# A change to a kernel

A Trainium2 kernel in raw Bass for eight cores. Each change is traced through the code before it is run; then its result is given, and at the end why.

## The inputs

From the reference program:

~~~python
D_MODEL = 1024
BATCH = 1
SEQ = 1024
DEPTH = 1
CHUNK = 64
Q_BLOCK = 128
HEAD_DIM = 64
NORM_EPS = 1e-6
DA_HEADS = 4
DA_QK_WIDTH = DA_HEADS * 2 * HEAD_DIM
DA_V_WIDTH = DA_HEADS * 2 * HEAD_DIM
SW_HEADS = 8
SW_KV_HEADS = 2
SW_WINDOW = 128
SW_PREV_CHUNKS = SW_WINDOW // CHUNK - 1
SW_Q_WIDTH = SW_HEADS * HEAD_DIM
SW_KV_WIDTH = SW_KV_HEADS * HEAD_DIM
SSM_INNER = D_MODEL
SSM_HEAD_DIM = 64
SSM_HEADS = SSM_INNER // SSM_HEAD_DIM
SSM_GROUPS = 2
SSM_STATE = 128
SSM_CONV = 4
SSM_CONV_DIM = SSM_INNER + 2 * SSM_GROUPS * SSM_STATE
MLP_HIDDEN = 4 * D_MODEL
N_BRANCHES = 3
IN_SPLITS = (DA_QK_WIDTH, DA_QK_WIDTH, DA_V_WIDTH,
             SW_Q_WIDTH, SW_KV_WIDTH, SW_KV_WIDTH,
             SSM_INNER, SSM_CONV_DIM, SSM_HEADS,
             N_BRANCHES * D_MODEL)
D_IN_PROJ = sum(IN_SPLITS)
BRANCH_WIDTHS = (DA_V_WIDTH, SW_Q_WIDTH, SSM_INNER)
BRANCH_IN = sum(BRANCH_WIDTHS)
N_ALIBI_HEADS = SW_HEADS + DA_HEADS
SW_SLOPES = ALIBI_SLOPES[:SW_HEADS]
~~~

The reference program's inputs, by name, type and shape, before any split over the cores:

~~~text
x: float32 [1, 1024, 1024]
c: float32 [1, 1024]
ada_w: float32 [1, 1024, 6144]
ada_b: float32 [1, 6144]
norm_mix_g: float32 [1, 1024]
w_in: float32 [1, 1024, 7952]
da_lambda_q1: float32 [1, 64]
da_lambda_k1: float32 [1, 64]
da_lambda_q2: float32 [1, 64]
da_lambda_k2: float32 [1, 64]
da_subln_g: float32 [1, 128]
sw_sinks: float32 [1, 8]
ssm_conv_w: float32 [1, 4, 1536]
ssm_conv_b: float32 [1, 1536]
ssm_dt_bias: float32 [1, 16]
ssm_A_log: float32 [1, 16]
ssm_D: float32 [1, 16]
ssm_norm_g: float32 [1, 1024]
w_branch: float32 [1, 2048, 1024]
w_out: float32 [1, 1024, 1024]
norm_mlp_g: float32 [1, 1024]
w_mlp1: float32 [1, 1024, 4096]
w_mlp2: float32 [1, 4096, 1024]
final_norm_g: float32 [1024]
~~~

## The kernel

This version passes the check below. Parts that the changes do not touch are left out, as marked.

~~~python
from contextlib import ExitStack
import numpy as np
import concourse.bass as bass
from concourse import mybir
F32 = mybir.dt.float32
F32R = mybir.dt.float32r
ALU = mybir.AluOpType
ACT = mybir.ActivationFunctionType
AX = mybir.AxisListType
CORES = 8
P = 128
T = 1024
D = 1024
KT = D // P
NB = T // P
OWN = T - P
HALF = 512
EPS = 1e-6
HD = 64
DA_HEADS = 4
# ... lines 21 to 25 left out
TAPS = 4
LAM_INIT = 0.8 - 0.6 * 1.0
DA_OUT = 1.0 - LAM_INIT
SCALE = HD ** -0.5
NEG = -1.0e30
CW = P + TAPS
# ... lines 32 to 52 left out
UNITS = [u for _, us in JOB_UNITS for u in us]
_at = UNITS.index("out00")
UNITS[_at:_at + 8] = [f"out{h}{2 * part + i}" for part in range(2) for h in range(2) for i in range(2)]
UNIT = {u: n for n, u in enumerate(UNITS)}
UNITS_OF = {name: [UNIT[u] for u in us] for name, us in JOB_UNITS}
LAST_UNIT = {}
for _j, _name in enumerate(JOBS):
    LAST_UNIT[_name] = max([UNIT[u] for _, us in JOB_UNITS[:_j + 1] for u in us])
N_UNITS = len(UNITS)
RAW = 4
MORE_RAW = 6
RAW_STAGES = [(0, RAW), ((UNIT["gate_a00"] + RAW) // RAW * RAW, RAW + 3)]
RAW_STAGES.append((RAW_STAGES[1][0] + 2 * RAW_STAGES[1][1], RAW + MORE_RAW))
RAW_SLOT, RAW_LOAD = [], []
for _n in range(N_UNITS):
    _from, _count = [stage for stage in RAW_STAGES if stage[0] <= _n][-1]
    RAW_SLOT.append((_n - _from) % _count)
    RAW_LOAD.append(RAW_SLOT.count(RAW_SLOT[-1]))
SPLIT = 5
WHOLE = [UNIT[u] for name, us in JOB_UNITS if name in ("branch_a0", "branch_a1") for u in us]
SPLIT_UNITS = [n for n in range(N_UNITS) if n not in WHOLE]
SPLIT_COUNT = [sum(m not in WHOLE for m in range(n + 1)) for n in range(N_UNITS)]
ADA_SUMS = [(s, h) for s in range(2, 6) for h in range(2)]
ADA_PIECES = 4
ADA_RING = 4
MIX_PIECES = 2 * KT
MIX_BUFFERS = 8
# ... lines 80 to 93 stand in the diff
_c = {True: 0, False: 0}
for _n in range(N_UNITS):
    _c[lo_on_pool(_n)] += _n not in WHOLE
    LO_COUNT.append(_c[lo_on_pool(_n)])
C_GMIX, C_GMLP, C_GSSM = 0, 8, 16
# ... lines 99 to 110 left out
K_ID, K_TRI, K_LOW, K_SUM, K_ALL = 0, P, 2 * P, 3 * P, 3 * P + HEADS
CHANNEL_TILES = 16
class Steps:
    def __init__(self, eng, sem):
        self.eng, self.sem, self.k = eng, sem, 0
    def mark(self, ins):
        ins.then_inc(self.sem, 1)
        self.k += 1
    def settle(self):
        self.eng.wait_ge(self.sem, self.k)
def build(nc, x_in, x_own_in, mix_in, ada_in, w_in, dt_in, par_in, con_in, da_tab, sw_tab, lam_in, fin_in, out):
    with ExitStack() as ctx:
        def sb(name, shape, dt=F32):
            return ctx.enter_context(nc.sbuf_tensor(name, shape, dt))
        h_hi = sb("h_hi", [P, KT, T], F32R)
        h_lo = sb("h_lo", [P, KT, T], F32R)
# ... lines 127 to 129 left out
        area = sb("area", [P, 8, T])
        ring = sb("ring", [P, ADA_RING, T])
        gates = sb("gates", [P, 3, T])
        maps = sb("maps", [P, 3, T])
# ... lines 134 to 136 left out
        bias = sb("bias", [P, T])
# ... lines 138 to 143 left out
        ones = sb("ones", [P, P])
        eps = sb("eps", [P, 1])
        dt_shift = sb("dt_shift", [P, 1])
        mod = sb("mod", [P, MODS])
        a_mix = sb("a_mix", [P, KT])
        a_mlp = sb("a_mlp", [P, KT])
# ... lines 150 to 155 left out
        mxp = sb("mxp", [P, 4])
# ... lines 157 to 159 left out
        sums = sb("sums", [P, 8])
        id_ = con[:, K_ID:K_ID + P]
# ... lines 162 to 167 left out
        dtm = maps[:, 2, :].rearrange("p (n x) -> p n x", n=8)
        ssm_state = bias
        a_tiles = bias[:, 0:HALF]
        tok, xd, btok = (2, 3), (4, 5), (6, 7)
        raw_units = [raw[:, n] for n in range(RAW)] + [area[:, 0], area[:, 1], area[:, 2], swb[:], maps[:, 0], maps[:, 1]]
        residual_rows, gate_mix_rows, gate_mlp_rows = area[:, 6, :], area[:, 7, :], ybuf[:]
# ... lines 174 to 179 stand in the diff
        st0, ms = st[:, 0:HALF], st[:, HALF:T]
        mix_columns = ms[:, 3 * P:3 * P + 2 * KT]
        mod_columns = ms[:, 2 * P:2 * P + MODS]
        rstd = tr[:]
        x1_rstd = st[:, 0:P]
        square_sums = acc[1][:].rearrange("p (c x) -> p c x", c=NB)
        squares = [maps[:, 0], maps[:, 1], xtok[:]]
        partial_sums = [maps[:, 2], gates[:, 2]]
        w_dt = ybuf[:, HALF:HALF + 2 * KT * HEADS].rearrange("p (k h) -> p k h", k=KT)
        dt_shift_sum = st[:, HALF - 1:HALF]
        mix_buffers = [swb[:], bias[:], gates[:, 0], gates[:, 1]] + [ring[:, n] for n in range(ADA_RING)]
        S = {}
        for name in """par_in id_in con_in lam_in wdt_in x_in0 x_in1 x_in2 x_in3 x_in4 x_in5 x_in6 x_in7
            mix_in0 mix_in1 mix_in2 mix_in3 mix_in4 mix_in5 mix_in6 mix_in7 raw_in0 raw_in1 raw_in2 raw_in3
            raw_in4 raw_in5 raw_in6 raw_in7 raw_in8 raw_in9
            ada_in0 ada_in1 ada_in2 ada_in3 sw_tab_in da_tab_in x_own_in fin_in out_saved
            hi_ready lo_pool lo_dve unit_done v_done turn_done acc_free0 acc_free1
            dve_own ready lam_dots lam_exps sq_ready sq_used sq_sum sq_fed root_ready root_inverted root_spread x_scaled root_loaded
# ... lines 198 to 200 left out
            csb_ready l_masked l_exp m_ready g_ready ydiag_done yoff_done y_part y_gated y_sq y_root y_ready mod_rest
# ... lines 202 to 205 left out
            x1_ready x1_sq x1_ms x1_root x1_turned x2_scaled x2_hi x2_lo rows_spread rows_taken
            hid_ready hid_turned hid_hi hid_lo f_ready f_sq f_ms f_root f_gained f_inverted f_out f_out_act""".split():
            S[name] = ctx.enter_context(nc.semaphore(name))
        x_in_s = [S[f"x_in{n}"] for n in range(KT)]
        mix_s = [S[f"mix_in{n}"] for n in range(MIX_BUFFERS)]
        raw_s = [S[f"raw_in{n}"] for n in range(RAW + MORE_RAW)]
        ada_s = [S[f"ada_in{n}"] for n in range(ADA_RING)]
# ... lines 213 to 218 stand in the diff
            return raw_units[RAW_SLOT[n]]
        def raw_loaded(n):
            return raw_s[RAW_SLOT[n]], 16 * RAW_LOAD[n]
        def lo_ready(n):
            return (S["lo_pool"] if lo_on_pool(n) else S["lo_dve"]), LO_COUNT[n]
        def job_done(name):
            if name in ("v0", "v2"):
                return S["v_done"], int(name[1]) // 2 + 1
            if UNITS_OF[name]:
                return S["unit_done"], LAST_UNIT[name] + 1
            return S["turn_done"], 1 + sum(not UNITS_OF[j] and j[0] != "v" for j in JOBS[:JOB[name]])
        def freed(name):
            return acc_free[JOB[name] % 2], JOB[name] // 2 + 1
        def result(name):
            return acc[JOB[name] % 2]
# ... lines 234 to 239 left out
        def x1_tile(ap, k):
            return ap[:, k, 3 * P:4 * P]
# ... lines 242 to 245 left out
        def _(sp):
# ... lines 247 to 250 left out
            def ada_piece(p):
                slot = p % ADA_RING
                if p < ADA_RING:
                    sp.wait_ge(S["mix_fed"], MIX_PIECES - ADA_RING + p + 1)
                elif slot == ADA_PIECES - 1:
                    sp.wait_ge(S["ada_cols"], p // ADA_PIECES)
                else:
                    sp.wait_ge(S["ada_step"], p - ADA_RING + 2)
                sp.dma_start(ring[:, slot, :], ada_in[p]).then_inc(ada_s[slot], 16)
            def x_tiles(ks):
                for k in ks:
# ... lines 262 to 271 left out
                    weights(q // 4)
                if q == 7:
                    sp.dma_start(con[:, P:K_ALL], con_in[:, P:K_ALL]).then_inc(S["con_in"], 16)
                    sp.dma_start(ybuf[:, HALF:HALF + 2 * KT * HEADS], dt_in).then_inc(S["wdt_in"], 16)
# ... lines 276 to 283 stand in the diff
                elif raw_before(n) is not None:
                    sp.wait_ge(*lo_ready(raw_before(n)))
                else:
                    sp.wait_ge(*((S["scored"], 2), (S["scored"], 4), (S["scored"], 6), (S["pv_done"], 2),
                                 (S["da_turned"], 2), (S["da_turned"], 3))[RAW_SLOT[n] - RAW])
                sp.dma_start(raw_unit(n), w_in[n]).then_inc(raw_loaded(n)[0], 16)
                if n == UNIT["z10"]:
                    sp.wait_ge(S["x_scaled"], 2 * KT)
                    sp.dma_start(maps[:, 0:2, :].rearrange("p a t -> p (a t)"), sw_tab).then_inc(S["sw_tab_in"], 16)
                for _ in range(due.get(n, 0)):
                    ada_piece(piece)
                    piece += 1
# ... lines 296 to 299 left out
        def _(pool):
            def lo(n):
                pool.wait_ge(S["hi_ready"], SPLIT_COUNT[n])
                pool.tensor_tensor(w_lo[:, split_slot(n)], raw_unit(n), w_hi[:, split_slot(n)].bitcast(F32), ALU.subtract
                                   ).then_inc(S["lo_pool"], 1)
# ... lines 305 to 308 left out
        def _(pe):
# ... lines 310 to 312 left out
            def buffer_free(name):
                if JOB[name] >= 2:
                    pe.wait_ge(*freed(JOBS[JOB[name] - 2]))
# ... lines 316 to 358 left out
            def ada_columns(n, dst):
                pe.wait_ge(S["ada_sum"], ADA_PIECES * (n + 1))
# ... lines 361 to 386 left out
            def square_round(i, src):
                for c in range(NB):
                    if c % 4 == 0:
                        pe.wait_ge(*((S["sq_used"], 3 + i) if i < 2 else (S["sq_sum"], 1 + c // 4)))
                    mm = pe.matmul(square_sums[:, c], src[:, c * P:(c + 1) * P], ones[:], start=i == 0 and c % 4 == 0,
# ... lines 392 to 398 left out
            pe.wait_ge(S["root_inverted"], 1)
            pe.wait_ge(S["id_in"], 16)
            for c in range(NB):
                mm = pe.matmul(tr[:, c * P:(c + 1) * P], rms[:, 2, c:c + 1].to_broadcast([P, P]), id_, start=True, stop=True)
                if c % 4 == 3:
# ... lines 404 to 409 stand in the diff
            def turn(i):
                pe.wait_ge(*freed(f"conv{i}"))
                if i:
                    pe.wait_ge(S["tok_ready"], i)
                for c in range(NB):
                    mm = pe.transpose(tr[:, c * P:(c + 1) * P], area[:, i % 2, c * P:(c + 1) * P], id_)
                mm.then_inc(S["turned"], 1)
            def state(i):
# ... lines 418 to 424 left out
                for c in range(NB - 1):
                    blk = slice(c * P, (c + 1) * P)
                    mm = pe.matmul(st[:, (i % 4) * P:(i % 4 + 1) * P], area[:, btok[g], blk], area[:, xd[i % 2], blk],
# ... lines 428 to 558 left out
            pe.wait_ge(*freed("swq"))
            pe.wait_ge(*freed("swkv"))
# ... lines 561 to 566 left out
            pe.wait_ge(*freed("q"))
# ... lines 568 to 584 left out
            def sw_scores(r):
                pe.wait_ge(*freed("turn_swqk"))
# ... lines 587 to 611 left out
            def da_scores(h):
                pe.wait_ge(*freed("turn_q"))
                pe.wait_ge(*freed(f"k{h}"))
# ... lines 615 to 627 left out
            def values(j):
                name, first = f"v{j}", j % 2 == 0
                units = UNITS_OF["v1" if j < 2 else "v3"]
                buffer_free(name)
                for c in range(2):
                    blk = slice((2 * j + c) * P, (2 * j + c + 1) * P)
# ... lines 634 to 651 left out
            def da_turn(h):
                pe.wait_ge(S["weighted"], h + 1)
                pe.wait_ge(S["biased"], 2 * DA_HEADS if h else 2 * DA_HEADS - 2)
# ... lines 655 to 659 left out
            def da_attend(h):
                pe.wait_ge(S["da_turned_sb"], h + 1)
                pe.wait_ge(S["biased"], 2 * DA_HEADS - 1)
                pe.wait_ge(*freed("v2"))
                pe.wait_ge(*freed("v3"))
# ... lines 665 to 670 left out
            def both(hi, lo, count):
                pe.wait_ge(S[hi], count)
                pe.wait_ge(S[lo], count)
# ... lines 674 to 677 left out
            pe.wait_ge(S["mod_rest"], 1)
# ... lines 679 to 708 left out
            pe.wait_ge(*freed("turn_y"))
# ... lines 710 to 713 left out
            pe.wait_ge(*freed("turn_sw"))
            rows_job("branch_b0", o_tile, 4)
# ... lines 716 to 718 left out
            pe.wait_ge(*freed("turn_da"))
# ... lines 720 to 730 left out
            rows_job("out0", merged_tile, 0, merged_ready, range(0, 2))
            merged_turn(1)
            rows_job("out1", merged_tile, 0, merged_ready, range(0, 2))
            rows_job("out0", merged_tile, 0, merged_ready, range(2, 4))
            rows_job("out1", merged_tile, 0, merged_ready, range(2, 4))
            def last_gate_rows(ks):
                for k in ks:
                    mm = pe.matmul(tr[:, k * P:(k + 1) * P], mod[:, 40 + k:41 + k].to_broadcast([P, P]), id_, start=True, stop=True)
                return mm
            buffer_free("turn_x1")
            for j in range(KT):
                pe.wait_ge(S["x1_ready"], j // 4 + 1)
                mm = pe.transpose(result("turn_x1")[:, j * P:(j + 1) * P], residual_rows[:, j * P:(j + 1) * P], id_)
                if j % 4 == 3:
                    mm.then_inc(S["x1_turned"], 1)
                if j == 3:
                    pe.wait_ge(S["merged_lo"], 2)
                    last_gate_rows(range(0, 5))
            pe.wait_ge(S["root_inverted"], 2)
            pe.wait_ge(S["o_clipped"], 2)
# ... lines 751 to 757 stand in the diff
                    pe.wait_ge(S["hid_hi"], j - 1)
                    pe.wait_ge(S["hid_lo"], j - 1)
                elif j == 0:
                    pe.wait_ge(S["rows_taken"], 1)
                for i in range(4):
                    at = (j % 2) * HALF + i * P
                    mm = pe.transpose(tr[:, at:at + P], ring[:, 0, at:at + P], id_)
                mm.then_inc(S["hid_turned"], 1)
            for j in range(8):
                rows_job(f"up{j}", x1_tile, 0, x1_ready if j == 0 else None)
# ... lines 768 to 777 left out
        def _(act):
            split = [0]
            def hi(n):
                act.wait_ge(*raw_loaded(n))
                if SPLIT_COUNT[n] > SPLIT:
                    act.wait_ge(S["unit_done"], SPLIT_UNITS[SPLIT_COUNT[n] - SPLIT - 1] + 1)
                act.activation(w_hi[:, split_slot(n)], raw_unit(n), ACT.Copy).then_inc(S["hi_ready"], 1)
            def hi_to(name, done=None):
                stop = LAST_UNIT[name] + 1 if done is None else UNITS_OF[name][0] + done
                while split[0] < min(stop + SPLIT - 1, N_UNITS):
                    if split[0] not in WHOLE:
                        hi(split[0])
                    split[0] += 1
            def take(name, dst, width, func):
                hi_to(name)
                act.wait_ge(*job_done(name))
                act.activation(dst, result(name)[:, 0:width], func).then_inc(freed(name)[0], 1)
            def root(dst, src, width, signal):
                act.activation(dst, src, ACT.Sqrt, bias=eps[:, 0:1], scale=1.0 / width).then_inc(signal, 1)
            act.wait_ge(S["ready"], 2)
            act.activation(sums[:, 0:1], eps[:, 0:1], ACT.Sqrt).then_inc(S["root_loaded"], 1)
            def root_of_sum(dst, second, squared, first_ready, signal):
                act.wait_ge(*squared)
                act.wait_ge(*first_ready)
                act.activation(dst, second, ACT.Sqrt, bias=sums[:, 2:3], scale=1.0 / D).then_inc(signal, 1)
# ... lines 803 to 808 left out
            def mix_taken(j):
# ... lines 810 to 812 left out
                act.activation(xtok[:, (j % 4) * 2 * P:(j % 4 + 1) * 2 * P], st[:, (j % 2) * 2 * P:(j % 2 + 1) * 2 * P], ACT.Copy
                               ).then_inc(S["mix_rows"], 1)
            def next_hi():
                hi(split[0])
                split[0] += 1
# ... lines 818 to 820 left out
            next_hi()
            def window_hi(k):
                for n in range(2):
                    half = slice(n * HALF, (n + 1) * HALF)
                    act.wait_ge(S["x_scaled"], 2 * k + n + 1)
                    act.activation(h_hi[:, k, half], area[:, k, half], ACT.Identity, bias=mod[:, k:k + 1]
                                   ).then_inc(S["h_hi_ready"], 1)
# ... lines 828 to 837 stand in the diff
            def conv_par(i, n):
                at = C_CONV + i * (TAPS + 1) + n
                return par[:, at:at + 1]
            def tap(i):
                name = f"conv{i}"
                if i:
                    hi_to(name)
# ... lines 845 to 851 left out
                act.activation(area[:, i % 2, :], result(name)[:], ACT.Identity, bias=conv_par(i, 4), scale=conv_par(i, 3)
                               ).then_inc(S["tap_done"], 1)
            def silu(i):
                act.wait_ge(S["turned"], i + 1)
                if i < GROUPS:
                    act.activation(area[:, btok[i], :], tr[:], ACT.Silu).then_inc(S["tok_ready"], 1)
                else:
# ... lines 859 to 862 left out
                    act.activation(xtok[:, j * P:(j + 1) * P], tr[:, OWN:T], ACT.Silu).then_inc(S["tok_ready"], 1)
            def own_b(g):
                act.wait_ge(*freed(f"conv{g}"))
                act.activation(b_own[:, g * P:(g + 1) * P], area[:, g, OWN:T], ACT.Silu).then_inc(S["b_own_ready"], 1)
            def save_state(g):
                act.wait_ge(S["state_done"], 4 * g + 4)
                act.activation(ssm_state[:, g * HALF:(g + 1) * HALF], st0, ACT.Copy).then_inc(S["state_saved"], 1)
# ... lines 870 to 872 left out
            act.activation(dt_shift[:], dt_shift_sum, ACT.Copy).then_inc(S["dt_shift_taken"], 1)
            act.wait_ge(S["dt_shift_taken"], 1)
            act.activation(area[:, 4, :], tr[:], ACT.Identity, bias=dt_shift[:, 0:1]).then_inc(S["dt_saved"], 1)
# ... lines 876 to 887 left out
            act.activation(dtm[:, 6, 0:HEADS], st[:, 2 * P:2 * P + HEADS], ACT.Exp).then_inc(S["cs_exps"], 1)
# ... lines 889 to 905 left out
            for g in range(GROUPS):
                act.activation(c_own[:, g * P:(g + 1) * P], result("C")[:, g * CW + TAPS:(g + 1) * CW], ACT.Identity,
                               bias=conv_par(10 + g, 4), scale=conv_par(10 + g, 3)).then_inc(S["c_tapped"], 1)
# ... lines 909 to 912 left out
            act.wait_ge(*freed("C"))
# ... lines 914 to 923 left out
            act.activation(blocks_of(swb[:, HALF + 2 * P:T]), rows[:, :, P:2 * P], ACT.Copy).then_inc(freed("swkv")[0], 1)
            take("q", area[:, 1, 0:HALF], HALF, ACT.Copy)
            save_state(1)
            def decay_within(g):
                act.wait_ge(S["l_masked"], g + 1)
                for r in range(GH):
                    h = g * GH + r
                    tile = area[:, 4 + g, r * P:(r + 1) * P]
                    last = act.activation(tile, tile, ACT.Exp, bias=dtm[:, 6, HEADS + h:HEADS + h + 1])
                last.then_inc(S["l_exp"], 1)
            decay_within(0)
            take("turn_swqk", swb[:, 0:HALF + 2 * P], HALF + 2 * P, ACT.Copy)
            take("k0", area[:, 0, :], T, ACT.Copy)
            decay_within(1)
            take("turn_q", qda[:], HALF, ACT.Copy)
# ... lines 939 to 941 left out
            take("k1", area[:, 1, :], T, ACT.Copy)
            gate("c", 1)
            take("k2", area[:, 2, :], T, ACT.Copy)
            gate("b", 0)
            hi_to("k3")
            act.wait_ge(S["y_gated"], 2)
            for g in range(GROUPS):
                cols = slice(g * HALF, (g + 1) * HALF)
# ... lines 950 to 956 stand in the diff
                for i in range(4):
                    s = 4 * r + i
                    p = maps[:, r, i * 2 * P:(i + 1) * 2 * P]
                    act.activation(p, p, ACT.Exp, bias=swm[:, 1, s:s + 1], scale=SCALE, accum_out=swm[:, 3, s:s + 1])
                act.activation(swm[:, 4, 4 * r:4 * r + 4], swm[:, 2, 4 * r:4 * r + 4], ACT.Exp).then_inc(S["sw_exped"], 1)
            def sw_piece(r):
                act.wait_ge(S["sw_turned"], r + 1)
                act.activation(area[:, 6 + r, :], tr[:], ACT.Copy).then_inc(S["sw_turned_sb"], 1)
            def turned_y():
                act.wait_ge(*job_done("turn_y"))
                for j in range(8):
                    act.activation(o_tile(h_hi, 8 + j), result("turn_y")[:, j * P:(j + 1) * P], ACT.Identity,
                                   scale=par[:, C_GSSM + j:C_GSSM + j + 1]).then_inc(S["o_hi_c"], 1)
            def turned_sw():
                act.wait_ge(*job_done("turn_sw"))
                act.activation(h_hi[:, 2:4, 0:2 * P], result("turn_sw")[:, 0:HALF].rearrange("p (a c) -> p a c", a=2), ACT.Copy
                               ).then_inc(S["o_hi_b"], 1)
            def da_exp(h):
                for m in range(2):
                    act.wait_ge(S["negmax"], 2 * h + m + 1)
# ... lines 977 to 990 stand in the diff
            turned_y()
            values(1)
            sw_piece(1)
            act.wait_ge(S["sw_out"], 2)
            act.activation(swb[:, 0:HALF], st0, ACT.Copy).then_inc(S["sw_copied"], 1)
# ... lines 996 to 1002 left out
            hi_to("gate_a0", 2)
            turned_map(0)
            hi_to("gate_a0")
            da_exp(3)
            hi_to("gate_a1", 2)
# ... lines 1008 to 1013 left out
            act.activation(sums[:, 0:1], eps[:, 0:1], ACT.Sqrt).then_inc(S["root_loaded"], 1)
# ... lines 1015 to 1017 left out
            act.activation(bias[:, 0:HALF], xtok[:, 0:HALF], ACT.Square).then_inc(S["o_sq"], 1)
            act.activation(bias[:, HALF:T], xtok[:, HALF:T], ACT.Square, scale=2.0 ** -30).then_inc(S["o_sq"], 1)
            hi_to("branch_c0")
            hi_to("branch_c1", 2)
            act.wait_ge(S["o_root"], 1)
            root(rms[:, 1, 0:DA_HEADS], rms[:, 0, 0:DA_HEADS], P, S["o_rooted"])
            hi_to("branch_c1")
            act.dma_start(residual_rows, x_own_in).then_inc(S["x_own_in"], 16)
            hi_to("branch_b0", 1)
            act.wait_ge(*job_done("turn_da"))
            act.activation(a_tiles, result("turn_da")[:, 0:HALF], ACT.Identity, scale=a_da[:, 0:1]
                           ).then_inc(freed("turn_da")[0], 1)
            hi_to("branch_a1")
            four = lambda ap: ap.rearrange("p (a c) -> p a c", a=4)
            for h in range(2):
                tiles, cols = slice(4 * h, 4 * h + 4), slice(h * HALF, (h + 1) * HALF)
                act.wait_ge(S["merged_turned"], h + 1)
                act.activation(h_hi[:, tiles, 2 * P:3 * P], four(tr[:, cols]), ACT.Copy).then_inc(S["merged_hi"], 1)
                if h == 0:
                    take("rows_mix", gate_mix_rows, T, ACT.Copy)
# ... lines 1038 to 1061 stand in the diff
                act.wait_ge(S["hid_turned"], j + 1)
                act.activation(h_hi[:, j, HALF:T], tr[:, (j % 2) * HALF:(j % 2 + 1) * HALF], ACT.Copy).then_inc(S["hid_hi"], 1)
            for j in range(8):
                take(f"up{j}", ring[:, 0, (j % 2) * HALF:(j % 2 + 1) * HALF], HALF, ACT.Relu)
                if j:
                    hidden_hi(j - 1)
            hi_to("down0", 4)
            hidden_hi(7)
            hi_to("down0")
            hi_to("down1")
            act.wait_ge(S["root_loaded"], 2)
            for h in range(2):
                cols = slice(h * HALF, (h + 1) * HALF)
                act.wait_ge(S["f_ready"], h + 1)
                act.activation(bias[:, cols], residual_rows[:, cols], ACT.Square, accum_out=sums[:, h:h + 1]).then_inc(S["f_sq"], 1)
            root_of_sum(sums[:, 3:4], sums[:, 1:2], (S["f_sq"], 2), (S["f_ms"], 1), S["f_root"])
            act.wait_ge(S["f_inverted"], 1)
            first = area[:, 3, 0:HALF]
            act.activation(first, first, ACT.Identity, scale=sums[:, 4:5]).then_inc(S["f_out_act"], 1)
            act.wait_ge(S["f_out_act"], 1)
            act.dma_start(out[:, 0:HALF], first).then_inc(S["out_saved"], 16)
        @block.vector
        def _(dve):
            own = Steps(dve, S["dve_own"])
            tt, stt, ts = dve.tensor_tensor, dve.scalar_tensor_tensor, dve.tensor_scalar
# ... lines 1087 to 1089 left out
            def lo(n):
                dve.wait_ge(S["hi_ready"], SPLIT_COUNT[n])
                tt(w_lo[:, split_slot(n)], raw_unit(n), w_hi[:, split_slot(n)].bitcast(F32), ALU.subtract
                   ).then_inc(S["lo_dve"], 1)
            def lo_to(name, done=None):
                stop = min((LAST_UNIT[name] + 1 if done is None else UNITS_OF[name][0] + done) + SPLIT - 1, N_UNITS)
                for n in range(split[0], stop):
                    if not lo_on_pool(n) and n not in WHOLE:
                        lo(n)
                split[0] = max(split[0], stop)
            dve.memset(ones[:], 1.0).then_inc(S["ready"], 1)
            dve.memset(eps[:], EPS).then_inc(S["ready"], 1)
            def sum_squares(out, parts, tiles, half=slice(0, T), signal="sq_used"):
                dve.wait_ge(S["sq_ready"], tiles)
                return tt(out[:, half], parts[0][:, half], parts[1][:, half], ALU.add).then_inc(S[signal], 1)
# ... lines 1105 to 1115 left out
            dve.reciprocal(rms[:, 2, :], rms[:, 1, :]).then_inc(S["root_inverted"], 1)
# ... lines 1117 to 1120 left out
            def ada_sum(piece, loaded, i, before, start=0):
                first, second = piece[:, 0:HALF], piece[:, HALF:T]
                dve.wait_ge(*loaded)
                if i == start:
                    ts(first, first, c_sb[:, 2 * i:2 * i + 1], None, ALU.mult).then_inc(S["ada_step"], 1)
                else:
                    dve.wait_ge(S["ada_sum"], summed[0])
                    stt(out=first, in0=first, scalar=c_sb[:, 2 * i:2 * i + 1], in1=before[:, HALF:T],
                        op0=ALU.mult, op1=ALU.add).then_inc(S["ada_step"], 1)
# ... lines 1130 to 1133 left out
            def ada_piece(p):
                slot = p % ADA_RING
                ada_sum(ring[:, slot], (ada_s[slot], 16 * (p // ADA_RING) + 16), p % ADA_PIECES, ring[:, (p - 1) % ADA_RING])
            piece = [0]
            def ada_after(name):
                for _ in range(ADA_AFTER[name]):
                    ada_piece(piece[0])
                    piece[0] += 1
            def mix_gain(j):
                tiles = lambda ap: ap.rearrange("p (a b) -> p a b", a=2)[:, :, j:j + 1]
                dve.wait_ge(S["mix_cols"], j + 1)
                tt(tiles(mod[:, 0:2 * KT]), tiles(mix_columns), tiles(par[:, C_ADAB:C_ADAB + 2 * KT]), ALU.add
                   ).then_inc(S["mix_taken"], 1)
                dve.wait_ge(S["mix_taken"], j + 1)
                stt(out=a_mix[:, j:j + 1], in0=mod[:, KT + j:KT + j + 1], scalar=1.0, in1=par[:, C_GMIX + j:C_GMIX + j + 1],
                    op0=ALU.add, op1=ALU.mult).then_inc(S["mix_gain"], 1)
            def x_scaled(k):
                dve.wait_ge(S["mix_gain"], k + 1)
                for n in range(2):
                    half = slice(n * HALF, (n + 1) * HALF)
                    dve.wait_ge(S["root_spread"], n + 1)
                    stt(out=area[:, k, half], in0=area[:, k, half], scalar=a_mix[:, k:k + 1], in1=rstd[:, half],
                        op0=ALU.mult, op1=ALU.mult).then_inc(S["x_scaled"], 1)
            def h_low(k):
                for n in range(2):
                    half = slice(n * HALF, (n + 1) * HALF)
                    dve.wait_ge(S["h_hi_ready"], 2 * k + n + 1)
# ... lines 1161 to 1171 stand in the diff
                return par[:, at:at + 1]
            def conv(i):
                name = f"conv{i}"
                psum, dst = result(name), area[:, i % 2, :]
                dve.wait_ge(*job_done(name))
                edge = of(psum[:, 0:OWN], P)[:, :, P - TAPS + 1:P]
                tt(edge, edge, valid[:, 0:NB - 1].unsqueeze(2).to_broadcast([P, NB - 1, TAPS - 1]), ALU.mult
                   ).then_inc(S["edge_done"], 1)
                dve.wait_ge(S["tap_done"], i + 1)
                for s in range(1, TAPS):
                    step = stt(out=dst[:, s:T], in0=psum[:, 0:T - s], scalar=conv_par(i, TAPS - 1 - s), in1=dst[:, s:T],
                               op0=ALU.mult, op1=ALU.add)
                    if s < TAPS - 1:
                        own.mark(step)
                        own.settle()
                step.then_inc(freed(name)[0], 1)
            def dt_x(j):
# ... lines 1189 to 1193 left out
                tt(heads(area[:, xd[j % 2], 0:OWN]), heads(area[:, tok[j % 2], 0:OWN]),
                   weight.unsqueeze(3).to_broadcast([P, NB - 1, 2, HD]), ALU.mult).then_inc(S["xd_ready"], 1)
# ... lines 1196 to 1200 left out
            for q in range(2):
                v = ybuf[:, 2 * q * HD:2 * (q + 1) * HD]
                dve.tensor_tensor_reduce(ybuf[:, (4 + q) * HD:(5 + q) * HD], v[:, 0:HD], v[:, HD:2 * HD], 1.0, 0.0,
                                         ALU.mult, ALU.add, lam[:, q:q + 1]).then_inc(S["lam_dots"], 1)
# ... lines 1205 to 1222 left out
            own.settle()
            own.mark(tt(s2, s_, s_, ALU.mult))
            own.settle()
            own.mark(ts(q_, s2, 1.0 / 15, None, ALU.mult))
            for odd in (13, 11, 9, 7, 5, 3):
                own.settle()
                own.mark(stt(out=q_, in0=q_, scalar=1.0 / odd, in1=s2, op0=ALU.add, op1=ALU.mult))
            own.settle()
            own.mark(stt(out=q_, in0=q_, scalar=1.0, in1=s_, op0=ALU.add, op1=ALU.mult))
            own.mark(ts(dtm[:, 3, :], dtm[:, 3, :], 0.0, None, ALU.max))
            own.settle()
            own.mark(stt(out=q_, in0=q_, scalar=2.0, in1=dtm[:, 3, :], op0=ALU.mult, op1=ALU.add))
            own.settle()
            dt_ = dtm[:, 4, :]
            own.mark(tt(heads(dt_), heads(q_), valid.unsqueeze(2).to_broadcast([P, NB, HEADS]), ALU.mult))
            own.settle()
# ... lines 1239 to 1251 stand in the diff
            conv(5)
            dt_x(2)
            ada_after("conv5")
            dt_x(3)
            conv(6)
            ada_after("conv6")
            conv(7)
            dt_x(4)
            ada_after("conv7")
            dve.wait_ge(*job_done("C"))
            c_psum = of(result("C")[:, 0:GROUPS * CW], CW)
            edge = c_psum[:, :, 0:TAPS]
            tt(edge, edge, valid[:, NB - 2:NB - 1].unsqueeze(2).to_broadcast([P, GROUPS, TAPS]), ALU.mult
               ).then_inc(S["edge_done"], 1)
            dve.wait_ge(S["c_tapped"], GROUPS)
            for s in range(1, TAPS):
                for g in range(GROUPS):
                    dst = c_own[:, g * P:(g + 1) * P]
                    step = stt(out=dst, in0=c_psum[:, g, TAPS - s:CW - s], scalar=conv_par(10 + g, TAPS - 1 - s), in1=dst,
# ... lines 1271 to 1275 left out
            step.then_inc(freed("C")[0], 1)
# ... lines 1277 to 1297 left out
            def weigh_decays(g):
                dve.wait_ge(S["l_exp"], g + 1)
                dve.wait_ge(S["g_ready"], 1)
                tt(of(area[:, 4 + g, :], P), of(area[:, 4 + g, :], P),
                   ms[:, g * P:(g + 1) * P].unsqueeze(1).to_broadcast([P, GH, P]), ALU.mult).then_inc(S["m_ready"], 1)
            def gather_y(g):
                cols = slice(g * HALF, (g + 1) * HALF)
# ... lines 1305 to 1310 left out
                tt(y, y, tr[:, cols], ALU.add).then_inc(S["y_part"], 1)
# ... lines 1312 to 1314 left out
                tt(ybuf[:, cols], ybuf[:, cols], y, ALU.mult).then_inc(S["y_gated"], 1)
# ... lines 1316 to 1335 left out
            for g in range(GROUPS):
                cols = slice(g * HALF, (g + 1) * HALF)
                ts(ybuf[:, cols], ybuf[:, cols], sums[:, 4 + g:5 + g], None, ALU.mult).then_inc(S["y_ready"], 1)
            def sw_soften(r):
# ... lines 1340 to 1342 left out
                tt(maps[:, r, :], (tr, st)[r][:], maps[:, r, :], ALU.add).then_inc(S["sw_biased"], 1)
# ... lines 1344 to 1349 left out
                tt(swm[:, 2, now], swm[:, 1, now], negsink[:, now], ALU.subtract).then_inc(S["sw_negmax"], 1)
            def sw_weigh(r):
# ... lines 1352 to 1358 left out
                tt(p, p, swm[:, 5, now].unsqueeze(2).to_broadcast([P, 4, 2 * P]), ALU.mult).then_inc(S["sw_weighted"], 1)
            lo_to("k3")
            dve.wait_ge(S["ada_cols"], len(ADA_SUMS))
            tt(mod[:, 2 * KT:MODS], mod_columns[:, 2 * KT:MODS], par[:, C_ADAB + 2 * KT:C_ADAB + MODS], ALU.add
               ).then_inc(S["mod_rest"], 1)
            dve.wait_ge(S["mod_rest"], 1)
# ... lines 1365 to 1369 left out
            def turned_y():
                for j in range(8):
                    dve.wait_ge(S["o_hi_c"], 4 * (j // 4) + 4)
                    step = stt(out=o_tile(h_lo, 8 + j), in0=result("turn_y")[:, j * P:(j + 1) * P],
                               scalar=par[:, C_GSSM + j:C_GSSM + j + 1], in1=o_tile(h_hi, 8 + j).bitcast(F32),
                               op0=ALU.mult, op1=ALU.subtract)
                step.then_inc(freed("turn_y")[0], 1)
            pairs = lambda ap: ap.rearrange("p (a c) -> p a c", a=2)
            def turned_sw():
                dve.wait_ge(S["o_hi_b"], 1)
                tt(h_lo[:, 2:4, 0:2 * P], pairs(result("turn_sw")[:, 0:HALF]), h_hi[:, 2:4, 0:2 * P].bitcast(F32), ALU.subtract
                   ).then_inc(freed("turn_sw")[0], 1)
            def da_bias(h, m):
# ... lines 1383 to 1394 stand in the diff
                if not biased:
                    da_biases(h)
                dve.wait_ge(S["exped"], 2 * h + 2)
                own.mark(dve.reciprocal(rc[:], sm[:]))
                own.settle()
                own.mark(ts(xtok[:], xtok[:], rc[:, 1:2], lam[:, 5:6], ALU.mult, ALU.mult))
                own.settle()
                stt(out=softmax_map[h], in0=softmax_map[h], scalar=rc[:, 0:1], in1=xtok[:], op0=ALU.mult, op1=ALU.add
                    ).then_inc(S["weighted"], 1)
                dve.wait_ge(S["weighted"], h + 1)
            def gated(b, h):
# ... lines 1406 to 1412 stand in the diff
                dve.wait_ge(*freed(name))
                if b != "c":
                    step = tt(merged, branch_gate["c"][:, cols] if b == "b" else merged, gate, ALU.add)
                    if b == "a":
                        step.then_inc(S["merged"], 1)
                    else:
                        own.mark(step)
                        own.settle()
            turned_y()
            lo_to("v1")
            lo_to("gate_b1")
# ... lines 1424 to 1426 left out
            lo_to("v3")
            da_weigh(2)
            lo_to("gate_a0", 1)
# ... lines 1430 to 1435 left out
            dve.wait_ge(S["pv_done"], DA_HEADS)
            ts(tight, st0, 2.0 ** 60, -2.0 ** 60, ALU.min, ALU.max).then_inc(S["o_clipped"], 1)
            ts(wide, st0, 2.0 ** 70, -2.0 ** 70, ALU.min, ALU.max).then_inc(S["o_clipped"], 1)
# ... lines 1439 to 1455 left out
            tt(s1, few, sq2, ALU.add).then_inc(S["o_root"], 1)
# ... lines 1457 to 1464 left out
            tt(of(tight, P), of(wide, P), fac.unsqueeze(2).to_broadcast([P, DA_HEADS, P]), ALU.mult).then_inc(S["o_ready"], 1)
# ... lines 1466 to 1472 left out
            for h in range(2):
                tiles, cols = slice(4 * h, 4 * h + 4), slice(h * HALF, (h + 1) * HALF)
                dve.wait_ge(S["merged_hi"], h + 1)
                tt(h_lo[:, tiles, 2 * P:3 * P], four(tr[:, cols]), h_hi[:, tiles, 2 * P:3 * P].bitcast(F32), ALU.subtract
                   ).then_inc(S["merged_lo"], 1)
                if h == 0:
                    lo_to("branch_a1")
            def residual(name, h, gate_rows, spare, signal):
                cols = slice(h * HALF, (h + 1) * HALF)
                dve.wait_ge(*job_done(name))
                tt(spare[:, cols], result(name)[:, 0:HALF], gate_rows[:, cols], ALU.mult).then_inc(freed(name)[0], 1)
                dve.wait_ge(*freed(name))
                tt(residual_rows[:, cols], residual_rows[:, cols], spare[:, cols], ALU.add).then_inc(signal, 1)
            dve.wait_ge(*freed("rows_mix"))
            dve.wait_ge(S["x_own_in"], 16)
            def first_mean(sum_, squared, signal):
                dve.wait_ge(squared, 1)
# ... lines 1490 to 1528 stand in the diff
                   ).then_inc(S["hid_lo"], 1)
            for j in range(8):
                name, cols = f"up{j}", slice((j % 2) * HALF, (j % 2 + 1) * HALF)
                lo_to(name)
                dve.wait_ge(*freed(name))
                tt(ring[:, 0, cols], ring[:, 0, cols], ring[:, 0, cols], ALU.mult).then_inc(S["hid_ready"], 1)
                if j:
                    hidden_lo(j - 1)
            lo_to("down0", 4)
            hidden_lo(7)
            dve.wait_ge(S["rows_taken"], 1)
            lo_to("down0")
            residual("down0", 0, gate_mlp_rows, maps[:, 2, :], S["f_ready"])
            lo_to("down1")
            first_mean(sums[:, 0:1], S["f_sq"], S["f_ms"])
            dve.wait_ge(S["fin_in"], 16)
            dve.wait_ge(S["f_ready"], 1)
            tt(area[:, 3, 0:HALF], residual_rows[:, 0:HALF], ring[:, 1, 0:HALF], ALU.mult).then_inc(S["f_gained"], 1)
# ... lines 1547 to 1549 left out
            dve.reciprocal(sums[:, 4:5], sums[:, 3:4]).then_inc(S["f_inverted"], 1)
# ... lines 1551 to 1561 left out
def shape_constants(core):
# ... lines 1563 to 1570 left out
    first = (CORES - 1 - core) * P
# ... lines 1572 to 1585 left out
def kernel(**inputs):
# ... lines 1587 to 1589 left out
    cols = lambda v: v.reshape(-1, P).T
# ... lines 1591 to 1642 left out
    maps = []
    for core in range(CORES):
        con, da_tab, sw_tab, valid = shape_constants(core)
# ... lines 1646 to 1662 left out
~~~

## The check

Each version is built for the chip and then run in the instruction-level simulator with its race detector on. The run must end, and the outputs must be finite and agree with the reference within bounds. A version can fail by a data race, a semaphore race, a deadlock, NaN or inf, wrong values, a read of memory that it has not written, or a refusal by the build. The simulator fills memory that was never written with NaN and refuses most reads of bytes that still belong to an earlier tile.

## Change 1, to the kernel above

~~~diff
--- before.py
+++ after.py
@@ -80,14 +80,15 @@
 MIX_GROUPS = 4
 CONV_LAG = 2
 LOOK = 2
-ADA_AFTER = {"conv3": 4, "conv4": 4, "conv5": 3, "conv6": 3, "conv7": 2, "C": 3, "conv8": 3, "conv9": 2,
+ADA_FIRST = 4
+ADA_AFTER = {"conv2": 2, "conv3": 2, "conv4": 4, "conv5": 4, "conv6": 3, "conv7": 2, "C": 3, "conv8": 2, "conv9": 2,
              "k0": 2, "gate_c0": 2, "k1": 2, "gate_c1": 2}
 MODS = 6 * KT
 DVE_UNITS = ("swkv1", "q1", "q3")
 def lo_on_pool(n):
     if n < 2 or UNITS[n] in DVE_UNITS:
         return False
-    if n >= UNIT["branch_c00"]:
+    if n >= UNIT["gate_a00"]:
         return False
     return n < UNIT["gate_c00"] or n % 3 == 0
 LO_COUNT = []
@@ -174,6 +175,7 @@
         softmax_map = [ring[:, 0], maps[:, 0], maps[:, 1], maps[:, 2]]
         branch_gate = {"c": gates[:, 0], "b": gates[:, 1], "a": gates[:, 2]}
         maps_turned = [ybuf, swb, bias, xtok]
+        bias_tables = [bias[:], ring[:, 1], bias[:], ring[:, 1]]
         acc = [ctx.enter_context(nc.psum_tensor(f"acc{i}", [P, T], F32)) for i in range(2)]
         tr = ctx.enter_context(nc.psum_tensor("tr", [P, T], F32))
         st = ctx.enter_context(nc.psum_tensor("st", [P, T], F32))
@@ -213,6 +215,8 @@
         acc_free = [S["acc_free0"], S["acc_free1"]]
         def raw_before(n):
             return next((m for m in range(n - 1, -1, -1) if RAW_SLOT[m] == RAW_SLOT[n]), None)
+        def bias_loaded(h):
+            return (ada_s[1], 16 * (len(ADA_SUMS) * ADA_PIECES // ADA_RING + h // 2 + 1)) if h % 2 else (S["da_tab_in"], 16 * (h // 2) + 16)
         def split_slot(n):
             return (SPLIT_COUNT[n] - 1) % SPLIT
         def raw_unit(n):
@@ -276,8 +280,10 @@
             weights(2)
             weights(3)
             sp.dma_start(ybuf[:, 0:4 * HD], lam_in).then_inc(S["lam_in"], 16)
-            piece = 0
-            due = {LAST_UNIT[name] + RAW + SPLIT - 1: count for name, count in ADA_AFTER.items()}
+            for piece in range(ADA_FIRST):
+                ada_piece(piece)
+            piece = ADA_FIRST
+            due = {LAST_UNIT[name] + RAW + SPLIT - 1: count for name, count in ADA_AFTER.items() if name not in ("conv2", "conv3")}
             for n in range(RAW, N_UNITS):
                 if raw_before(n) in WHOLE:
                     sp.wait_ge(S["unit_done"], raw_before(n) + 1)
@@ -404,6 +410,9 @@
                     mm.then_inc(S["root_spread"], 1)
             mix_turn(0)
             mix_rows(1)
+            buffer_free("conv1")
+            pe.matmul(result("conv1")[:, 0:HALF].rearrange("p (a c) -> p a c", c=P), id_, ones[:].unsqueeze(1).to_broadcast([P, 4, P]),
+                      start=True, stop=True)
             mix_turn(1)
             def window_ready(k):
                 pe.wait_ge(S["h_low"], 2 * k + 2)
@@ -751,7 +760,7 @@
             pe.matmul(x1_rstd, sums[:, 5:6].to_broadcast([P, P]), id_, start=True, stop=True).then_inc(S["root_spread"], 1)
             last_gate_rows(range(5, KT)).then_inc(S["rows_spread"], 1)
             def x1_ready(k):
-                pe.wait_ge(S["x2_lo"], k // 2 + 1)
+                pe.wait_ge(S["x2_lo"], k + 1)
             def hidden_turn(j):
                 pe.wait_ge(S["hid_ready"], j + 1)
                 if j >= 2:
@@ -828,10 +837,9 @@
             window_hi(0)
             mix_taken(1)
             window_hi(1)
+            next_hi()
             for k in range(2, KT):
                 mix_taken(k)
-                if k == 2:
-                    next_hi()
                 window_hi(k)
             next_hi()
             next_hi()
@@ -950,7 +958,7 @@
                 act.activation(area[:, 6, cols], ybuf[:, cols], ACT.Square, accum_out=sums[:, g:g + 1]).then_inc(S["y_sq"], 1)
             act.wait_ge(S["y_sq"], GROUPS)
             root(sums[:, 2:4], sums[:, 0:2], HALF, S["y_root"])
-            act.dma_start(bias[:], da_tab[0]).then_inc(S["da_tab_in"], 16)
+            act.dma_start(bias_tables[0], da_tab[0]).then_inc(bias_loaded(0)[0], 16)
             take("k3", area[:, 3, :], T, ACT.Copy)
             def sw_exp(r):
                 act.wait_ge(S["sw_negmax"], r + 1)
@@ -977,14 +985,16 @@
                     p = softmax_map[h] if m == 0 else xtok[:]
                     col = 2 * (h % 2) + m
                     act.activation(p, p, ACT.Exp, bias=mx[:, col:col + 1], accum_out=sm[:, m:m + 1]).then_inc(S["exped"], 1)
-                if h + 1 < DA_HEADS:
-                    act.dma_start(bias[:], da_tab[h + 1]).then_inc(S["da_tab_in"], 16)
+                if h + 2 < DA_HEADS:
+                    act.dma_start(bias_tables[h + 2], da_tab[h + 2]).then_inc(bias_loaded(h + 2)[0], 16)
             def values(j):
                 take(f"v{j}", area[:, 4 + j, :], T, ACT.Copy)
             def turned_map(h):
                 act.wait_ge(S["da_turned"], h + 1)
                 act.activation(maps_turned[h][:], tr[:], ACT.Copy).then_inc(S["da_turned_sb"], 1)
             sw_exp(0)
+            act.wait_ge(S["mod_rest"], 1)
+            act.dma_start(bias_tables[1], da_tab[1]).then_inc(bias_loaded(1)[0], 16)
             sw_exp(1)
             values(0)
             sw_piece(0)
@@ -1038,24 +1048,31 @@
                     hi_to("out0", 1)
             act.wait_ge(S["merged"], 2)
             act.dma_start(ring[:, 1, :], fin_in).then_inc(S["fin_in"], 16)
-            for h in range(2):
+            def x1_square(h):
                 cols = slice(h * HALF, (h + 1) * HALF)
-                hi_to("out0", 6 + h)
                 act.wait_ge(S["x1_ready"], h + 1)
                 act.activation(bias[:, cols], residual_rows[:, cols], ACT.Square, accum_out=sums[:, 6 + h:7 + h]).then_inc(S["x1_sq"], 1)
+            def x1_scaled(ks):
+                for k in ks:
+                    blk = slice(k * P, (k + 1) * P)
+                    step = act.activation(area[:, 5, blk], result("turn_x1")[:, blk], ACT.Copy, scale=a_mlp[:, k:k + 1])
+                return step
+            hi_to("out0", 6)
+            x1_square(0)
+            act.wait_ge(S["x1_turned"], 1)
+            x1_scaled(range(0, 4)).then_inc(S["x1_turned"], 1)
+            x1_square(1)
             root_of_sum(sums[:, 3:4], sums[:, 7:8], (S["x1_sq"], 2), (S["x1_ms"], 1), S["x1_root"])
-            act.wait_ge(S["x1_turned"], 2)
-            for k in range(4, KT):
-                blk = slice(k * P, (k + 1) * P)
-                step = act.activation(area[:, 5, blk], result("turn_x1")[:, blk], ACT.Copy, scale=a_mlp[:, k:k + 1])
-            step.then_inc(freed("turn_x1")[0], 1)
+            act.wait_ge(S["x1_turned"], 3)
+            x1_scaled(range(6, KT)).then_inc(freed("turn_x1")[0], 1)
             for k in range(KT):
                 if k == 4:
+                    hi_to("out0", 7)
+                if k == 6:
                     hi_to("out1")
-                act.wait_ge(S["x2_scaled"], k // 2 + 1)
-                step = act.activation(x1_tile(h_hi, k), area[:, 5, k * P:(k + 1) * P], ACT.Identity, bias=mod[:, 24 + k:25 + k])
-                if k % 2:
-                    step.then_inc(S["x2_hi"], 1)
+                act.wait_ge(S["x2_scaled"], (1, 2, 3, 3, 4, 4, 5, 5)[k])
+                act.activation(x1_tile(h_hi, k), area[:, 5, k * P:(k + 1) * P], ACT.Identity, bias=mod[:, 24 + k:25 + k]
+                               ).then_inc(S["x2_hi"], 1)
             act.wait_ge(S["rows_spread"], 1)
             act.activation(gate_mlp_rows, tr[:], ACT.Copy).then_inc(S["rows_taken"], 1)
             def hidden_hi(j):
@@ -1161,11 +1178,13 @@
                     stt(out=h_lo[:, k, half], in0=area[:, k, half], scalar=mod[:, k:k + 1], in1=h_hi[:, k, half].bitcast(F32),
                         op0=ALU.add, op1=ALU.subtract).then_inc(S["h_low"], 1)
             for k in range(KT):
+                if k == 0:
+                    lo(0)
                 mix_gain(k)
                 x_scaled(k)
-                if k in (0, CONV_LAG):
-                    lo(k // CONV_LAG)
                 h_low(k)
+                if k == CONV_LAG - 1:
+                    lo(1)
             split[0] = 2
             def conv_par(i, n):
                 at = C_CONV + i * (TAPS + 1) + n
@@ -1239,13 +1258,14 @@
             stt(out=heads(dtm[:, 0, :]), in0=heads(dt_), scalar=-1.0, in1=exp_a[:].unsqueeze(1).to_broadcast([P, NB, HEADS]),
                 op0=ALU.mult, op1=ALU.mult).then_inc(S["dt_ready"], 1)
             conv(2)
+            ada_after("conv2")
             conv(3)
+            ada_after("conv3")
             dve.wait_ge(S["cs_exps"], 1)
             own.mark(tt(dtm[:, 5, 0:last], dtm[:, 5, 0:last], dtm[:, 4, 0:last], ALU.mult))
             ts(dtm[:, 6, HEADS:2 * HEADS], st[:, 2 * P:2 * P + HEADS], -1.0, None, ALU.mult).then_inc(S["decay_ready"], 1)
             own.settle()
             dt_x(0)
-            ada_after("conv3")
             conv(4)
             dt_x(1)
             ada_after("conv4")
@@ -1383,12 +1403,12 @@
                 col = 2 * (h % 2) + m
                 p = softmax_map[h] if m == 0 else xtok[:]
                 dve.wait_ge(S["scored"], 2 * h + m + 1)
-                dve.tensor_tensor_reduce(p, (st, tr)[m][:], bias[:], SCALE, NEG, ALU.add, ALU.max, mxp[:, col:col + 1]
+                dve.tensor_tensor_reduce(p, (st, tr)[m][:], bias_tables[h], SCALE, NEG, ALU.add, ALU.max, mxp[:, col:col + 1]
                                          ).then_inc(S["biased"], 1)
                 dve.wait_ge(S["biased"], 2 * h + m + 1)
                 ts(mx[:, col:col + 1], mxp[:, col:col + 1], -1.0, None, ALU.mult).then_inc(S["negmax"], 1)
             def da_biases(h):
-                dve.wait_ge(S["da_tab_in"], 16 * h + 16)
+                dve.wait_ge(*bias_loaded(h))
                 da_bias(h, 0)
                 da_bias(h, 1)
             def da_weigh(h, biased=False):
@@ -1406,7 +1426,7 @@
                 name, cols = f"branch_{b}{h}", slice(h * HALF, (h + 1) * HALF)
                 gate = branch_gate[b][:, cols]
                 merged = area[:, 3, cols]
-                if b != "c":
+                if b != "c" and name != "branch_b0":
                     lo_to(name, len(UNITS_OF[name]) - 1)
                 dve.wait_ge(*job_done(name))
                 tt(gate, result(name)[:, 0:HALF], gate, ALU.mult).then_inc(freed(name)[0], 1)
@@ -1490,39 +1510,42 @@
                 ts(sums[:, 2:3], sum_, 1.0 / D, EPS, ALU.mult, ALU.add).then_inc(signal, 1)
             lo_to("out0", 5)
             residual("out0", 0, gate_mix_rows, maps[:, 2, :], S["x1_ready"])
+            residual("out1", 1, gate_mix_rows, maps[:, 2, :], S["x1_ready"])
+            first_mean(sums[:, 6:7], S["x1_sq"], S["x1_ms"])
             lo_to("out0", 6)
-            first_mean(sums[:, 6:7], S["x1_sq"], S["x1_ms"])
-            residual("out1", 1, gate_mix_rows, maps[:, 2, :], S["x1_ready"])
-            dve.wait_ge(S["x1_turned"], 1)
-            for k in range(4):
+            dve.wait_ge(S["x1_root"], 1)
+            dve.reciprocal(sums[:, 5:6], sums[:, 3:4]).then_inc(S["root_inverted"], 1)
+            dve.wait_ge(S["x1_turned"], 3)
+            for k in (4, 5):
                 blk = slice(k * P, (k + 1) * P)
                 step = ts(area[:, 5, blk], result("turn_x1")[:, blk], a_mlp[:, k:k + 1], None, ALU.mult)
             own.mark(step)
-            dve.wait_ge(S["x1_root"], 1)
-            dve.reciprocal(sums[:, 5:6], sums[:, 3:4]).then_inc(S["root_inverted"], 1)
-            def x2_scaled(n):
-                if n < 2:
-                    own.settle()
-                else:
-                    dve.wait_ge(*freed("turn_x1"))
-                dve.wait_ge(S["root_spread"], 3)
-                cols = area[:, 5, n * 2 * P:(n + 1) * 2 * P]
-                tt(pairs(cols), pairs(cols), x1_rstd.unsqueeze(1).to_broadcast([P, 2, P]), ALU.mult).then_inc(S["x2_scaled"], 1)
-            def x2_lo(n):
-                dve.wait_ge(S["x2_hi"], n + 1)
-                for k in (2 * n, 2 * n + 1):
-                    step = stt(out=x1_tile(h_lo, k), in0=area[:, 5, k * P:(k + 1) * P], scalar=mod[:, 24 + k:25 + k],
-                               in1=x1_tile(h_hi, k).bitcast(F32), op0=ALU.add, op1=ALU.subtract)
-                step.then_inc(S["x2_lo"], 1)
-            x2_scaled(0)
-            x2_scaled(1)
+            def x2_scaled(first, count):
+                cols = area[:, 5, first * P:(first + count) * P]
+                tt(cols.rearrange("p (a c) -> p a c", c=P), cols.rearrange("p (a c) -> p a c", c=P),
+                   x1_rstd.unsqueeze(1).to_broadcast([P, count, P]), ALU.mult).then_inc(S["x2_scaled"], 1)
+            def x2_lo(k):
+                dve.wait_ge(S["x2_hi"], k + 1)
+                stt(out=x1_tile(h_lo, k), in0=area[:, 5, k * P:(k + 1) * P], scalar=mod[:, 24 + k:25 + k],
+                    in1=x1_tile(h_hi, k).bitcast(F32), op0=ALU.add, op1=ALU.subtract).then_inc(S["x2_lo"], 1)
+            dve.wait_ge(S["root_spread"], 3)
+            x2_scaled(0, 1)
+            x2_scaled(1, 1)
             x2_lo(0)
-            x2_scaled(2)
             x2_lo(1)
-            x2_scaled(3)
-            lo_to("out1")
+            x2_scaled(2, 2)
             x2_lo(2)
             x2_lo(3)
+            own.settle()
+            x2_scaled(4, 2)
+            lo_to("out0", 7)
+            x2_lo(4)
+            x2_lo(5)
+            dve.wait_ge(*freed("turn_x1"))
+            x2_scaled(6, 2)
+            lo_to("out1")
+            x2_lo(6)
+            x2_lo(7)
             def hidden_lo(j):
                 dve.wait_ge(S["hid_hi"], j + 1)
                 tt(h_lo[:, j, HALF:T], tr[:, (j % 2) * HALF:(j % 2 + 1) * HALF], h_hi[:, j, HALF:T].bitcast(F32), ALU.subtract
~~~

### Trace

1. The diff, hunk by hunk.
 - `ADA_AFTER` is redistributed, `ADA_FIRST = 4` added, and `lo_on_pool` cut at `gate_a00`.
 - `bias_tables` puts odd tables in `ring[:, 1]`; `bias_loaded` uses `ada_s[1]` for them.
 - SP issues four ada pieces before the raw loop.
 - PE gains one unsignalled matmul into `result("conv1")`.
 - `x1_ready(k)` now waits for `x2_lo` of k+1.
 - ACT moves one `next_hi()`, loads tables two heads ahead, and rewrites the x1 tail around `x1_scaled`.
 - DVE moves `lo(0)`, `lo(1)` and `ada_after`, reads `bias_tables[h]`, skips one `lo_to` for `branch_b0`, and rewrites the x1 and x2 tail.

2. Ada totals. The old counts before `k0` are 4+4+3+3+2+3+3+2 = 24. The new ones are 2+2+4+4+3+2+3+2+2 = 24. With 8 more, both give 32 = 8 sums × 4 pieces. Cumulative counts: old 4, 8, 11, 14, 16, 19, 22, 24 from conv3; new 4, 8, 12, 15, 17, 20, 22, 24. The new count never trails the old, so a PE `ada_columns` at an unchanged place finds its sum no later in DVE order. Its placement is left out.

3. Does SP stall on early pieces? Piece 0 waits `mix_fed` ≥ 16-4+0+1 = 13, and piece 3 waits 16. The first RAW = 4 raw units are requested earlier on SP. The visible `conv_par`/window code uses units 0 and 1 there, so the mix phase does not appear to need unit 4. Pieces 0 to 3 match conv2 (2) plus conv3 (2), and `due` omits those two names. For piece 7, slot 3 waits `ada_cols` ≥ 1, which needs `ada_sum` 4; DVE reaches that after conv3, before it wants piece 4.

4. Bias tables. `ada_s[1]` receives 32/4 = 8 loads, 128. `bias_loaded(1)` is 16·(8+0+1) = 144 and `bias_loaded(3)` is 160. Table 0 waits `da_tab_in` 16, table 2 waits 32. Can table 1 overwrite an ada piece in `ring[:, 1]`? ACT first does `act.wait_ge(S["mod_rest"], 1)`, and DVE signals that after `ada_cols` reaches 8, by which point slot 1's last piece has been summed. Table h+2 replaces table h after ACT waited `negmax` 2h+2, which follows both `biased` reads. `fin_in` writes `ring[:, 1]` after `merged` 2, much later. These overwrites are ordered.

5. The warm matmul. It follows the PE wait on `root_inverted`, so the square sums in `acc[1]` have been consumed, and `id_in` was waited for. Its output is 4×128 = 512 fp32 columns, one bank. The later conv1 group is on the same queue. `buffer_free("conv1")` waits for nothing if JOB is below 2; the job list is left out.

6. Early `lo`. ACT runs one `next_hi()` before `window_hi(0)` and the second after `window_hi(1)`. DVE runs `lo(0)` at k = 0 and `lo(1)` after `h_low(1)`, which itself needs `window_hi(1)`. There is no cycle. The Pool cutoff feeds `LO_COUNT` and both engines' tests alike. Whether the omitted lines cover `branch_b0`'s low units in time cannot be read; the lookahead of SPLIT-1 = 4 units helps any earlier `lo_to("branch_c1")`.

7. `x1_turned` now has two producers: PE at j = 3 and j = 7, and ACT after tiles 0 to 3. ACT's wait for 1 precedes ACT's own increment, so only PE can meet it. The waits for 3 need all three increments. Nothing waits for 2, so no ambiguous wait exists here.

8. The x2 counts. DVE increments `x2_scaled` for tile 0, tile 1, tiles 2–3, 4–5 and 6–7, giving 1 to 5. ACT's table (1, 2, 3, 3, 4, 4, 5, 5) matches. `x2_hi` and `x2_lo` each reach 8, and `x1_ready(7)` waits 8. Tiles 0 to 3 in `area[:, 5]` come from ACT and are covered by DVE's `x1_turned` 3; tiles 4–5 by `own.settle()`; tiles 6–7 by `freed("turn_x1")`. The SBUF data is ordered. ACT's `hi_to("out0", 7)` reaches unit out+10, needing out+5 done, which PE finished before the transposes' second half could start.

9. The PSUM side of the same code. `result("turn_x1")` is [P, 1024] fp32, two banks: tiles 0–3 at columns 0–511, tiles 4–7 at 512–1023. ACT reads bank 0 after PE's first signal while PE writes tiles 4–7 in bank 1, so those are apart. After the third count, which instructions touch bank 1?
 - ACT: `act.wait_ge(S["x1_turned"], 3)`, then `x1_scaled(range(6, KT))`, columns 768–1023.
 - DVE: wait `x1_root` 1, reciprocal, `dve.wait_ge(S["x1_turned"], 3)`, then `for k in (4, 5)`, columns 512–767.
 Both cover 128 partitions of one 2 KiB bank.

10. Does a line order these two? ACT's root raises `x1_root` before its tile reads, so DVE is released by that root only; ACT goes straight on to tile 6. ACT's `freed("turn_x1")` signal is waited for by DVE only after its tiles 4–5. DVE's `own` mark is waited for only by DVE. No edge runs in either direction, and both engines start within about one small instruction of each other.

11. Is read against read harmless? The Trainium skill's PSUM page states that any pairing of two different engines on one bank and quadrant at once raises the collision, ScalarE read with VectorE read included, and that disjoint columns do not help; the colliding reads return wrong data. The old code gave DVE tiles 0–3 and ACT tiles 4–7, one bank each. The existing `turned_y` waits `4 * (j // 4) + 4` although `o_hi_c` counts single tiles, which holds DVE off a whole bank until ACT has left it. The new split lacks such a wait.

12. Forecast. The counts, tables and SBUF orders close on visible lines. The unordered ACT and DVE reads of the upper `turn_x1` bank stay open, with the engines likely to overlap, and a bank conflict counts as a data race. Residual doubt is whether the detector reports read against read. The expected first failure is that conflict.

Verdict before the run: it fails with a data race (chance of passing: 39 in 100).

### Result

The version failed with a data race.

~~~text
PsumBankConflict: PSUM bank conflict (core 0): DVE READ(acc0) and the earlier Activation READ(acc0) both use PSUM bank 1, partitions 0-31, and nothing orders them: the earlier instruction is Activation instruction #263 and engine DVE is only synchronized with Activation instructions through #261.
Prior Instruction I-4102 : ACT Activation out=[dt.float32@area_set+6016:[[8192, 128], [1, 128]]] in=[dt.float32@acc0_set+896:[[1024, 128], [1, 128]], 0, dt.float32@a_mlp_set+7:[[8, 128], [1, 1]], 0] func=ActivationFunctionType.Copy  update:S[acc_free0]++1
Current Instruction I-5120 : DVE TensorScalarPtr wait:S[x1_turned]>=3 out=[dt.float32@area_set+5632:[[8192, 128], [1, 128]]] in=[dt.float32@acc0_set+512:[[1024, 128], [1, 128]], dt.float32@a_mlp_set+4:[[8, 128], [1, 1]]] op0=AluOpType.mult reverse0=False op1=AluOpType.bypass reverse1=False apply_transpose=False is_tensor_scalar_addr=False is_scalar_tensor_tensor=False is_tensor_tensor_scan=False negate_second_output=False 
~~~

## Trying a fix

Steps 9 to 11 found it: Activation #263 (I-4102, acc0+896, tile 7) and DVE I-5120 (acc0+512, tile 4) share bank 1, and DVE knows only #261. A repair needs one edge; holding ACT for DVE also keeps `acc_free0` behind both reads.

~~~diff
--- before.py
+++ after.py
@@ -1064,5 +1064,5 @@
             x1_square(1)
             root_of_sum(sums[:, 3:4], sums[:, 7:8], (S["x1_sq"], 2), (S["x1_ms"], 1), S["x1_root"])
-            act.wait_ge(S["x1_turned"], 3)
+            act.wait_ge(S["x1_turned"], 4)
             x1_scaled(range(6, KT)).then_inc(freed("turn_x1")[0], 1)
             for k in range(KT):
@@ -1520,5 +1520,5 @@
                 blk = slice(k * P, (k + 1) * P)
                 step = ts(area[:, 5, blk], result("turn_x1")[:, blk], a_mlp[:, k:k + 1], None, ALU.mult)
-            own.mark(step)
+            step.then_inc(S["x1_turned"], 1)
             def x2_scaled(first, count):
                 cols = area[:, 5, first * P:(first + count) * P]
@@ -1537,5 +1537,5 @@
             x2_lo(2)
             x2_lo(3)
-            own.settle()
+            dve.wait_ge(S["x1_turned"], 4)
             x2_scaled(4, 2)
             lo_to("out0", 7)
~~~

DVE raises the fourth `x1_turned` after its reads of tiles 4 and 5, and ACT reads tiles 6 and 7 only then. The fourth increment follows DVE's own wait for 3, so that wait stays unambiguous; DVE needs only `x1_root` and three earlier counts, so no cycle forms. `x2_scaled(4, 2)` waits for the same count in place of the removed mark. The remaining risk is a hidden fault in the later x2 or MLP tail, partly left out. Chance of passing: 86 in 100.

The patched version passed the check.

The run confirms that no fault is left that the check finds; the patched version was not run on a chip. The patch cures the fault with one edge and gives up the overlap of ACT's tiles 6 and 7 with DVE's tiles 4 and 5. The forecast's "DVE needs only `x1_root` and three earlier counts" is false: `lo_to("out0", 6)`, both `residual` calls and `first_mean` stand earlier on DVE, with their own waits.

## Why change 1 failed

The rule is on the Trainium skill's PSUM page and in the message: two engines that access one bank and quadrant at the same time collide, reads and disjoint columns included, and here nothing orders the two.

Before the change DVE took `range(4)` and ACT `range(4, KT)`, one bank each, and that kept the reads apart. A chip run (not run) would be harmed if the reads overlapped.

The trace in hindsight. The forecast before the run was right. Steps 9 to 11 decided it, and their finding that no wait orders the two reads holds. Step 10's "DVE is released by that root only" is too strong: DVE also waits for `x1_turned` 3, as step 9 lists. That count comes from PE and from ACT's tiles 0 to 3, which stand before the root, so it does not order DVE behind ACT's tiles 6 and 7. Recounted and sound: 24 pieces early and 32 in all, waits of 144 and 160, and the `x2_scaled` table ending at 5.

Step 10's "within about one small instruction of each other" is a guess about timing that the check did not need. Steps 2, 3, 5 and 6 lean partly on left-out lines. The result settles step 12's doubt: the detector does report read against read. No second fault showed in the patched version.

To carry over. When tiles of one PSUM tensor are re-divided between ScalarE and VectorE, map each engine's columns to 2 KiB banks and find a wait that orders any two engines left in one bank and 32-partition quadrant, even if both only read disjoint columns.
